# A change to a kernel

A Trainium2 kernel in Tile for eight cores. Each change is traced through the code before it is run; then its result is given, and at the end why.

## The inputs

From the reference program:

~~~python
D_MODEL = 2048
BATCH = 1
SEQ = 256
DEPTH = 1
RET_HEADS = 4
RET_HEAD_DIM = 256
RET_WIDTH = RET_HEADS * RET_HEAD_DIM
RET_CHUNK = 128
RET_ROPE_THETA = 10000.0
MOBA_HEADS = 8
MOBA_HEAD_DIM = 128
MOBA_WIDTH = MOBA_HEADS * MOBA_HEAD_DIM
MOBA_BLOCK = 256
MOBA_TOPK = 3
MOBA_Q_CHUNK = 64
ROPE_THETA = 500000.0
ROT_DIM = MOBA_HEAD_DIM // 4
D_FF = 5632
CONV_WIDTH = 3
EPS = 1e-6
IN_SIZES = (RET_WIDTH, RET_WIDTH, RET_WIDTH, RET_WIDTH,
            MOBA_WIDTH, MOBA_WIDTH, MOBA_WIDTH,
            D_MODEL, D_MODEL)
IN_TOTAL = sum(IN_SIZES)
kernel_name = "hybrid_retention_moba_convffn"
_drawn_inputs = setup_float32
def setup_float32(seed: int = 0) -> dict:
    key = jax.random.key(0)
    ks = jax.random.split(key, 14)
    f32 = jnp.float32
    def normal(k, shape, scale):
        return jax.random.normal(k, shape, f32) * scale
    def gain(k, shape):
        return 1.0 + 0.05 * jax.random.normal(k, shape, f32)
    return {
        "x": jax.random.normal(ks[0], (BATCH, SEQ, D_MODEL), f32),
        "attn_norm_w": gain(ks[1], (DEPTH, D_MODEL)),
        "w_in": normal(ks[2], (DEPTH, D_MODEL, IN_TOTAL), D_MODEL ** -0.5),
        "ret_norm_w": gain(ks[3], (DEPTH, RET_WIDTH)),
        "w_ret_up": normal(ks[4], (DEPTH, RET_WIDTH, D_MODEL), RET_WIDTH ** -0.5),
        "w_moba_up": normal(ks[5], (DEPTH, MOBA_WIDTH, D_MODEL), MOBA_WIDTH ** -0.5),
        "w_out": normal(ks[6], (DEPTH, D_MODEL, D_MODEL), D_MODEL ** -0.5),
        "ffn_norm_w": gain(ks[7], (DEPTH, D_MODEL)),
        "w_ffn_up": normal(ks[8], (DEPTH, D_MODEL, 2 * D_FF), D_MODEL ** -0.5),
        "conv_w": normal(ks[9], (DEPTH, CONV_WIDTH, 2 * D_FF), CONV_WIDTH ** -0.5),
        "conv_b": normal(ks[10], (DEPTH, 2 * D_FF), 0.01),
        "w_ffn_down": normal(ks[11], (DEPTH, D_FF, D_MODEL), D_FF ** -0.5),
        "final_norm_w": gain(ks[12], (D_MODEL,)),
    }
def setup_float32(seed=0):
    import zlib
    import numpy as np
    out = dict(_drawn_inputs(seed))
    spreads = {}
    factors = {'ret_norm_w': 3.491, 'conv_b': 8.0}
    for name, (base, spread) in spreads.items():
        noise = np.random.default_rng([zlib.crc32(name.encode()), seed]).standard_normal(out[name].shape)
        drawn = base * np.exp(spread * noise) if base else spread * noise
        out[name] = __import__('jax').numpy.asarray(drawn.astype(out[name].dtype))
    for name, factor in factors.items():
        out[name] = (out[name] * factor).astype(out[name].dtype)
    return out
def setup_inputs():
    return {k: jnp.asarray(v).astype(jnp.bfloat16) for k, v in setup_float32(0).items()}
~~~

## The kernel

This version passes the check below.

~~~python
import math
from contextlib import ExitStack
import ml_dtypes
import numpy as np
from concourse import bass, mybir
from concourse.libnrt import PhysicalAddress, logical_to_physical_core_id
from concourse.kernels.custom_comms.operand import DstId, remote_transfer
BF = mybir.dt.bfloat16
F32 = mybir.dt.float32
F16 = mybir.dt.float16
ACTF = mybir.ActivationFunctionType
ALU = mybir.AluOpType
AX = mybir.AxisListType
EPS = 1e-6
GROUPS = [list(range(8))]
CORES = ("core_a", "core_b", "hbm")
def input_shard_spec():
    return {
        "w_ret_up": (None, None, CORES),
        "w_moba_up": (None, None, CORES),
        "w_out": (None, None, CORES),
        "w_ffn_down": (None, CORES, None),
        "ret_norm_w": (None, CORES),
        "ffn_norm_w": (None, CORES),
        "final_norm_w": (CORES,),
    }
def _tables():
    pos = np.arange(256, dtype=np.float32)
    f = np.float32(10000.0) ** (-np.arange(0, 256, 2, dtype=np.float32) / np.float32(256))
    ang = (pos[:, None] * f[None, :]).T
    cos, sin = np.cos(ang).astype(np.float32), np.sin(ang).astype(np.float32)
    f2 = np.float32(500000.0) ** (-np.arange(0, 32, 2, dtype=np.float32) / np.float32(32))
    ang2 = (pos[:, None] * f2[None, :]).T
    c2, s2 = np.cos(ang2).astype(np.float32), np.sin(ang2).astype(np.float32)
    rotm = np.concatenate([np.concatenate([c2, c2], 0), np.concatenate([-s2, s2], 0)], 1)
    perm = np.zeros((32, 32), np.float32)
    for m in range(32):
        perm[(m + 16) % 32, m] = 1.0
    i = np.arange(128, dtype=np.float64)
    dec = np.zeros((4, 128, 256), np.float64)
    for h in range(4):
        lg = np.log1p(-np.exp2(-5.0 - h))
        d = i[None, :] - i[:, None]
        diag = np.where(d >= 0, np.exp(lg * np.maximum(d, 0)), 0.0)
        dec[h, :, 0:128] = diag
        dec[h, :, 128:256] = np.exp(lg * (128 + d))
    dec /= 16.0
    tri = np.where(i[None, :] <= i[:, None], 0.0, -1e30)
    return cos, sin, rotm.astype(np.float32), perm, dec.astype(np.float32).reshape(512, 256), tri
def _phys(arm):
    base = arm.logical - arm.logical % 8
    return [logical_to_physical_core_id(base + r, arm.node_id_4 & 1, trn_type="TRN2") for r in range(8)]
def kernel(tc, ins, outs):
    with ExitStack() as es:
        _body(es, tc, ins, outs[0])
def _body(es, tc, ins, out):
    nc = tc.nc
    sb = es.enter_context(tc.sbuf_pool(name="sb", bufs=1))
    big = es.enter_context(tc.sbuf_pool(name="big", bufs=1))
    tmp = es.enter_context(tc.sbuf_pool(name="tmp", bufs=2))
    psp = es.enter_context(tc.psum_pool(name="psp", bufs=8))
    PE, V, S, G, SP = nc.tensor, nc.vector, nc.scalar, nc.gpsimd, nc.sync
    ET = mybir.EngineType
    def T(name, shape, dt=BF):
        return sb.tile(shape, dt, name=name)
    def bank(name, shape, dt=F32):
        return psp.tile(shape, dt, name=name, tag="b")
    def after(inst, target):
        tc.add_manual_dep(inst.ins, target.ins.name, mybir.DependencyInfo(mybir.DependencyClass.Sync, mybir.DependencyReason.DATA))
    cos, sin, rotm, perm, dec, tri = _tables()
    eye = np.eye(128, dtype=np.float32)
    d_idb = nc.inline_tensor(np.concatenate([eye, tri], 1).astype(ml_dtypes.bfloat16), name="c_idb")
    d_rope = nc.inline_tensor((0.25 * np.concatenate([cos, sin], axis=1)).astype(np.float16), name="c_rope")
    d_rotm = nc.inline_tensor(rotm.astype(np.float16), name="c_rotm")
    d_perm = nc.inline_tensor(perm.astype(ml_dtypes.bfloat16), name="c_perm")
    d_dec = nc.inline_tensor((16.0 * dec).astype(np.float16), name="c_dec")
    x = ins["x"][0]
    w_in = ins["w_in"][0].rearrange("(k p) c -> p k c", p=128)
    w_up = ins["w_ffn_up"][0].rearrange("(k p) c -> p k c", p=128)
    Q1 = T("Q1", [128, 2, 256])
    K1 = T("K1", [128, 2, 256])
    VV = T("VV", [128, 2, 2, 128])
    RG = T("RG", [128, 2, 128])
    MQ = T("MQ", [128, 256])
    MK = T("MK", [128, 256])
    ag1r = T("ag1r", [128, 8, 256])
    ag1m = T("ag1m", [128, 8, 256])
    ag2 = [T(f"ag2_{t}", [128, 8, 2, 128]) for t in range(2)]
    ag3 = [T(f"ag3_{t}", [128, 8, 2, 128]) for t in range(2)]
    agss = T("agss", [128, 8, 2], F32)
    ag5s = [T(f"ag5s_{t}", [128, 8, 3], F32) for t in range(2)]
    shared = [Q1, K1, VV, RG, MQ, MK, ag1r, ag1m, *ag2, *ag3, agss, *ag5s]
    cc = es.enter_context(tc.collective(replica_groups=GROUPS, shared_outs=[t[:] for t in shared], sems=20))
    sems = list(cc.sems)
    es.enter_context(tc.manual_schedule(engines={ET.PE, ET.SP, ET.Activation, ET.DVE, ET.Pool}))
    wz = T("wz", [128, 128])
    V.memset(wz[:], 0.0)
    vt = T("vt", [19, 128])
    cvt = T("cvt", [8, 704])
    def warm(n):
        wm = bank("wm", [128, 128])
        for i in range(n):
            PE.matmul(wm[:], wz[:], wz[:], start=True, stop=True)
    warm(34)
    wact = T("wact", [128, 1], F32)
    S.activation(out=wact[:], in_=wz[:, 0:1], func=ACTF.Exp)
    pidv = V.partition_id()
    WIN = 3
    hist = []
    def load(out_, in_, hold=None, win=WIN):
        d = SP.dma_start(out=out_, in_=in_)
        if win and len(hist) >= win:
            after(d, hist[-win])
        if hold is not None:
            after(d, hold)
        hist.append(d)
        return d
    idt = T("idt", [128, 2, 128])
    idb, trib = idt[:, 0, :], idt[:, 1, :]
    SP.dma_start(out=idt[:], in_=d_idb[:, :].rearrange("p (a c) -> p a c", a=2))
    xs = big.tile([128, 2, 2048], BF, name="xs", tag="xs")
    for j in range(4):
        (S, SP, S, SP)[j].dma_start(
            out=xs[:, :, j * 512:(j + 1) * 512],
            in_=x.rearrange("(t p) d -> p t d", p=128)[:, :, j * 512:(j + 1) * 512],
        )
        if j == 1:
            SP.dma_start(out=vt[0:16, :], in_=ins["attn_norm_w"][0].rearrange("(k c) -> k c", c=128))
    pid = SP.partition_id()
    par = pid % 2
    wbig = big.tile([128, 3, 16, 256], BF, name="wbig", tag="wbig")
    w1, w2, w3 = wbig[:, 0], wbig[:, 1], wbig[:, 2]
    off = pid * 128 + par * 896
    def load_w(w, o):
        for j in range(4):
            ks = slice(4 * j, 4 * j + 4)
            load(w[:, ks, :], w_in[:, ks, bass.ds(o, 256)], win=None)
    load_w(w3, off + 4096)
    idf = T("idf", [128, 128], F32)
    V.tensor_copy(out=idf[:], in_=idb)
    rotm_t = T("rotm", [32, 2, 256], F16)
    S.dma_start(out=rotm_t[:], in_=d_rotm[:, :].rearrange("p (a t) -> p a t", a=2))
    prm = T("prm", [32, 32])
    S.dma_start(out=prm[:], in_=d_perm[:, :])
    load_w(w1, off)
    ropeh = T("ropeh", [128, 2, 256], F16)
    SP.dma_start(out=ropeh[:], in_=d_rope[:, :].rearrange("p (a t) -> p a t", a=2))
    load_w(w2, off + 2048)
    dect = T("dect", [128, 256], F16)
    SP.dma_start(out=dect[:], in_=d_dec[bass.ds((pid // 2) * 128, 128), :])
    wmv = T("wmv", [128, 16, 128])
    small = []
    wgr = T("wgr", [128, 16, 256])
    wgm = T("wgm", [128, 16, 256])
    small.append(lambda: SP.dma_start(out=vt[16:17, :], in_=ins["ret_norm_w"][:, :]))
    small.append(lambda: SP.dma_start(out=vt[17:19, :], in_=ins["ffn_norm_w"][0].rearrange("(k c) -> k c", c=128)))
    cw, cb = ins["conv_w"][0], ins["conv_b"]
    ca, cbo = pid * 704, pid * 704 + 5632
    xo = T("xo", [128, 2, 256])
    for s in range(4):
        row = (cw[s:s + 1] if s < 3 else cb)[0].rearrange("(h c) -> h c", h=2)
        small.append(lambda s=s, row=row: SP.dma_start(out=cvt[2 * s:2 * s + 2, :], in_=row[:, bass.ds(ca, 704)]))
    def smalls(n):
        for _ in range(min(n, len(small))):
            small.pop(0)()
    def stream(w, src, n):
        step = w.shape[1] // n
        for j in range(n):
            ks = slice(step * j, step * j + step)
            load(w[:, ks, :], src(ks))
            smalls(1)
    wmu = T("wmu", [128, 8, 256])
    wru = T("wru", [128, 8, 256])
    stream(wmv, lambda ks: w_in[:, ks, bass.ds(pid * 128 + 6144, 128)], 4)
    stream(wgr, lambda ks: w_in[:, ks, bass.ds(pid * 256 + 7168, 256)], 4)
    stream(wgm, lambda ks: w_in[:, ks, bass.ds(pid * 256 + 9216, 256)], 4)
    stream(wmu, lambda ks: ins["w_moba_up"][0].rearrange("(k p) c -> p k c", p=128)[:, ks, :], 2)
    stream(wru, lambda ks: ins["w_ret_up"][0].rearrange("(k p) c -> p k c", p=128)[:, ks, :], 2)
    smalls(99)
    onf = T("onf", [128, 128], F32)
    V.memset(onf[:], 1.0)
    onb = T("onb", [128, 1])
    V.memset(onb[:], 1.0)
    mhalf = T("mhalf", [128, 2], F32)
    V.memset(mhalf[:], -0.5)
    def bcast(dst, src, pattern="R p f -> S p R f", rearrange=False):
        sem = sems.pop(0)
        kw = {"rearrange" if rearrange else "repeat": pattern}
        inc = cc.remote_dma_broadcast_einops(dst, src, remote_sem=sem, **kw)
        trig = cc.last_trigger
        cc.wait_inc(sem, inc, acquire=[dst])
        return trig
    def pair_send(plan, acquire):
        sem = sems.pop(0)
        for arm in tc.SwitchCoreId([mybir.EngineType.Pool], n=128):
            ph = _phys(arm)
            me = arm.logical % 8
            trs, e = [], 0
            for other, dst, src, n in plan(me % 2):
                pa = PhysicalAddress.from_phys(ph[me ^ 1] if other else ph[me])
                trs.append(remote_transfer(
                    dst_ids=[DstId(rid=arm.pa.rid, pnc=pa.pnc)], dma_engine_mask=((1 << n) - 1) << e,
                    remote_sem=sem.sem, src=src, dst=dst))
                e += n
            cc.remote_dma_fused(trs)
        cc.wait_inc(sem, 16, acquire=acquire)
    def rsqrt(dst, ssum, scale, n):
        v = tmp.tile([128, n], F32, name="rsq_v", tag="rsq_v")
        V.tensor_scalar(out=v[:], in0=ssum, scalar1=scale, scalar2=EPS, op0=ALU.mult, op1=ALU.add)
        G.tensor_tensor(out=dst, in0=v[:], in1=mhalf[:, 0:n], op=ALU.pow)
    def diags(col):
        dgs = []
        for t in range(2):
            dg = tmp.tile([128, 128], F32, name="dg", tag="dg")
            V.tensor_scalar(out=dg[:], in0=idf[:], scalar1=col[:, t:t + 1], scalar2=None, op0=ALU.mult)
            dgs.append(dg)
        return dgs
    def bcast_rows(dgs, name):
        ps = bank(name, [128, 256])
        for t in range(2):
            PE.matmul(ps[:, t * 128:(t + 1) * 128], onf[:], dgs[t][:], start=True, stop=True)
        return ps
    pg = bank("pg", [128, 128], BF)
    gn = T("gn", [128, 16], F32)
    xT = big.tile([128, 16, 256], BF, name="xT", tag="xT")
    ss = T("ss", [128, 2, 2], F32)
    q3p = bank("q3p", [128, 2, 256])
    trs = []
    def transposes(j):
        tr = bank("tr", [128, 4, 256], BF)
        trs.append(tr)
        for kk in range(4):
            k = 4 * j + kk
            for t in range(2):
                PE.transpose(tr[:, kk, t * 128:(t + 1) * 128], xs[:, t, k * 128:(k + 1) * 128], idb)
        if j == 0:
            PE.transpose(pg[:, 0:16], vt[0:16, :], idt[0:16, 0, 0:16])
            V.tensor_copy(out=gn[:], in_=pg[:, 0:16])
    def evac(j, n):
        for kk in range(4):
            k = 4 * j + kk
            if kk >= n:
                S.activation(out=xT[:, k, :], in_=trs[j][:, kk, :], func=ACTF.Copy, scale=gn[:, k:k + 1])
            else:
                V.tensor_scalar(out=xT[:, k, :], in0=trs[j][:, kk, :], scalar1=gn[:, k:k + 1], scalar2=None, op0=ALU.mult)
    def squares(h, t):
        junk = tmp.tile([128, 1024], BF, name="junk", tag="junk", bufs=1)
        S.activation(out=junk[:], in_=xs[:, t, h * 1024:(h + 1) * 1024], func=ACTF.Square, accum_out=ss[:, t, h:h + 1])
    def proj_T(ps, w, j):
        for kk in range(4):
            k = 4 * j + kk
            for c in range(2):
                mm = PE.matmul(ps[:, c, :], w[:, k, c * 128:(c + 1) * 128], xT[:, k, :], start=(k == 0 and c == 0), stop=(k == 15 and c == 1))
        return mm
    def proj_N(ps, w, j):
        for kk in range(4):
            k = 4 * j + kk
            for t in range(2):
                PE.matmul(ps[:, t, :], xT[:, k, t * 128:(t + 1) * 128], w[:, k, :], start=(k == 0 and t == 0), stop=(k == 15 and t == 1))
    for j in range(4):
        transposes(j)
    for h in range(2):
        for t in range(2):
            squares(h, t)
    for j in range(4):
        evac(j, 4)
    for j in range(4):
        proj_T(q3p, w3, j)
    sst = T("sst", [128, 2], F32)
    V.tensor_reduce(out=sst[:], in_=ss[:], axis=AX.X, op=ALU.add)
    rstd = T("rstd", [128, 2], F32)
    rsqrt(rstd[:], sst[:], 1.0 / 2048, 2)
    dgs = diags(rstd)
    qs = T("qs", [32, 2, 256])
    S.activation(out=qs[:], in_=q3p[0:32], func=ACTF.Copy)
    q1p = bank("q1p", [128, 2, 256])
    proj_T(q1p, w1, 0)
    t3 = [big.tile([32, 2, 256], F32, name=f"t3{a}", tag=f"f2{a}") for a in "ab"]
    for c in range(2):
        V.tensor_tensor(out=t3[0][:, c, :], in0=q3p[0:32, c, :], in1=rotm_t[:, 0, :], op=ALU.mult)
    rsp = bcast_rows(dgs, "rsp")
    rsb = T("rsb", [128, 256], F32)
    S.activation(out=rsb[:], in_=rsp[:], func=ACTF.Copy)
    psw = bank("psw", [32, 2, 256])
    PE.matmul(psw[:], prm[:], qs[:], start=True, stop=True)
    for c in range(2):
        V.tensor_tensor(out=t3[1][:, c, :], in0=psw[:, c, :], in1=rotm_t[:, 1, :], op=ALU.mult)
    V.tensor_tensor(out=t3[0][:], in0=t3[0][:], in1=t3[1][:], op=ALU.add)
    qk3 = T("qk3", [128, 2, 256])
    for c in range(2):
        V.tensor_tensor(out=qk3[:, c, :], in0=q3p[:, c, :], in1=rsb[:], op=ALU.mult)
    for c in range(2):
        V.tensor_tensor(out=qk3[0:32, c, :], in0=t3[0][:, c, :], in1=rsb[0:32], op=ALU.mult)
    def plan3(p):
        d = MQ if p == 0 else MK
        return [(0, d[:], qk3[:, p], 8), (1, d[:], qk3[:, 1 - p], 8)]
    pair_send(plan3, [MQ[:], MK[:]])
    for j in range(1, 4):
        proj_T(q1p, w1, j)
    rp = big.tile([128, 2, 256], F32, name="rope", tag="rope")
    for a in range(2):
        V.tensor_tensor(out=rp[:, a, :], in0=ropeh[:, a, :], in1=rsb[:], op=ALU.mult)
    qk1 = T("qk1", [128, 2, 256])
    t1 = big.tile([128, 2, 256], F32, name="t1", tag="f2a")
    t2 = big.tile([128, 2, 256], F32, name="t2", tag="f2b")
    for c in range(2):
        V.tensor_tensor(out=t1[:, c, :], in0=q1p[:, c, :], in1=rp[:, 0, :], op=ALU.mult)
        V.tensor_tensor(out=t2[:, c, :], in0=q1p[:, 1 - c, :], in1=rp[:, 1, :], op=ALU.mult)
    V.tensor_tensor(out=qk1[:, 0, :], in0=t1[:, 0, :], in1=t2[:, 0, :], op=ALU.subtract)
    V.tensor_tensor(out=qk1[:, 1, :], in0=t1[:, 1, :], in1=t2[:, 1, :], op=ALU.add)
    V.tensor_copy(out=xo[:], in_=xs[:, :, bass.ds(pidv * 256, 256)])
    def plan1(p):
        d = Q1 if p == 0 else K1
        return [(0, d[:], qk1[:], 8), (1, d[:], qk1[:], 8)]
    pair_send(plan1, [Q1[:], K1[:]])
    w2p = bank("w2p", [128, 2, 256])
    proj_N(w2p, w2, 0)
    proj_N(w2p, w2, 1)
    ms = bank("ms", [128, 384])
    PE.matmul(ms[:, 0:128], MQ[:, 0:128], MK[:, 0:128], start=True, stop=False)
    PE.matmul(ms[:, 128:384], MQ[:, 128:256], MK[:], start=False, stop=False)
    PE.matmul(ms[:, 0:128], idb, trib, start=False, stop=False)
    PE.matmul(ms[:, 256:384], idb, trib, start=False, stop=True)
    mx = T("mx", [128, 2], F32)
    V.reduce_max(out=mx[:, 0:1], in_=ms[:, 0:128], axis=AX.X)
    V.reduce_max(out=mx[:, 1:2], in_=ms[:, 128:384], axis=AX.X)
    sc = 128.0 ** -0.5
    nmx = T("nmx", [128, 2], F32)
    V.tensor_scalar(out=nmx[:], in0=mx[:], scalar1=-sc, scalar2=None, op0=ALU.mult)
    pexp = big.tile([128, 384], F32, name="pexp", tag="f2b")
    sm = T("sm", [128, 2], F32)
    S.activation(out=pexp[:, 0:128], in_=ms[:, 0:128], func=ACTF.Exp, bias=nmx[:, 0:1], scale=sc, accum_out=sm[:, 0:1])
    S.activation(out=pexp[:, 128:384], in_=ms[:, 128:384], func=ACTF.Exp, bias=nmx[:, 1:2], scale=sc, accum_out=sm[:, 1:2])
    rsm = T("rsm", [128, 2], F32)
    V.reciprocal(out=rsm[:], in_=sm[:])
    pb = T("pb", [128, 384])
    V.tensor_scalar(out=pb[:, 0:128], in0=pexp[:, 0:128], scalar1=rsm[:, 0:1], scalar2=None, op0=ALU.mult)
    V.tensor_scalar(out=pb[:, 128:384], in0=pexp[:, 128:384], scalar1=rsm[:, 1:2], scalar2=None, op0=ALU.mult)
    proj_N(w2p, w2, 2)
    proj_N(w2p, w2, 3)
    w2s = T("w2s", [128, 2, 2, 128])
    for t in range(2):
        S.activation(out=w2s[:, :, t, :], in_=w2p[:, t, :].rearrange("p (h c) -> p h c", h=2), func=ACTF.Copy, scale=rstd[:, t:t + 1])
    def plan2(p):
        if p == 0:
            return [(0, VV[:], w2s[:], 8), (1, VV[:, 0], w2s[:, 1], 4), (1, VV[:, 1], w2s[:, 0], 4)]
        return [(0, RG[:], w2s[:, 1], 8), (1, RG[:], w2s[:, 0], 8)]
    pair_send(plan2, [VV[:], RG[:]])
    sp_ = bank("sp_", [128, 384])
    for c in range(2):
        PE.matmul(sp_[:, 0:256], K1[:, c, 0:128], Q1[:, c, :], start=(c == 0), stop=False)
    for c in range(2):
        PE.matmul(sp_[:, 256:384], K1[:, c, 128:256], Q1[:, c, 128:256], start=False, stop=(c == 1))
    sT = T("sT", [128, 384])
    V.tensor_tensor(out=sT[:, 0:256], in0=sp_[:, 0:256], in1=dect[:], op=ALU.mult)
    V.tensor_tensor(out=sT[:, 256:384], in0=sp_[:, 256:384], in1=dect[:, 0:128], op=ALU.mult)
    mvp = bank("mvp", [128, 2, 128])
    for k in range(16):
        for t in range(2):
            PE.matmul(mvp[:, t, :], xT[:, k, t * 128:(t + 1) * 128], wmv[:, k, :], start=(k == 0 and t == 0), stop=(k == 15 and t == 1))
    mv = T("mv", [128, 2, 128])
    for t in range(2):
        S.activation(out=mv[:, t, :], in_=mvp[:, t, :], func=ACTF.Copy, scale=rstd[:, t:t + 1])
    tg = {}
    def gates():
        for name, wt in (("gr", wgr), ("gm", wgm)):
            gp = bank(name + "p", [128, 2, 256])
            for k in range(16):
                for c in range(2):
                    PE.matmul(gp[:, c, :], wt[:, k, c * 128:(c + 1) * 128], xT[:, k, :], start=(k == 0 and c == 0), stop=(k == 15 and c == 1))
                    yield
            gs = T(name + "s", [128, 2, 256])
            for c in range(2):
                V.tensor_tensor(out=gs[:, c, :], in0=gp[:, c, :], in1=rsb[:], op=ALU.mult)
            th = T(name + "t", [128, 2, 256])
            S.activation(out=th[:], in_=gs[:], func=ACTF.Tanh, scale=0.5)
            tg[name] = th
    gen = gates()
    def fill(n):
        for _ in range(n):
            if next(gen, 1) is not None:
                break
    pT = bank("pT", [128, 384], BF)
    for i in range(3):
        PE.transpose(pT[:, i * 128:(i + 1) * 128], pb[:, i * 128:(i + 1) * 128], idb)
    pTs = T("pTs", [128, 384])
    V.tensor_copy(out=pTs[:], in_=pT[:])
    rth = T("rth", [128, 2, 128])
    S.activation(out=rth[:], in_=RG[:], func=ACTF.Tanh, scale=0.5)
    gsl = T("gsl", [128, 2, 128])
    V.scalar_tensor_tensor(out=gsl[:], in0=rth[:], scalar=1.0, in1=RG[:], op0=ALU.add, op1=ALU.mult)
    pv = bank("pv", [128, 32], BF)
    PE.transpose(pv[:, 0:19], vt[:], idt[0:19, 0, 0:19])
    vn = T("vn", [128, 3], F32)
    V.tensor_copy(out=vn[:], in_=pv[:, 16:19])
    rnh = T("rnh", [128, 1], F32)
    V.tensor_scalar(out=rnh[:], in0=vn[:, 0:1], scalar1=0.5, scalar2=None, op0=ALU.mult)
    op_ = bank("op_", [128, 2, 256])
    PE.matmul(op_[:, 0, :], sT[:, 0:128], VV[:, :, 0, :], start=True, stop=False)
    PE.matmul(op_[:, 1, :], sT[:, 128:256], VV[:, :, 0, :], start=False, stop=False)
    PE.matmul(op_[:, 1, :], sT[:, 256:384], VV[:, :, 1, :], start=False, stop=True)
    rss = T("rss", [128, 2], F32)
    for t in range(2):
        junk = tmp.tile([128, 1024], BF, name="junk", tag="junk", bufs=1)
        S.activation(out=junk[:, 0:256], in_=op_[:, t, :], func=ACTF.Square, accum_out=rss[:, t:t + 1])
    rr = T("rr", [128, 2], F32)
    rsqrt(rr[:], rss[:], 1.0 / 256, 2)
    og = T("og", [128, 2, 128])
    for t in range(2):
        V.scalar_tensor_tensor(out=og[:, t, :], in0=op_[:, t, 0:128], scalar=rr[:, t:t + 1], in1=gsl[:, t, :], op0=ALU.mult, op1=ALU.mult)
    om = bank("om", [128, 256])
    PE.matmul(om[:, 0:128], mv[:, 0, :], pTs[:, 0:128], start=True, stop=False)
    PE.matmul(om[:, 128:256], mv[:, 0, :], pTs[:, 128:256], start=False, stop=False)
    PE.matmul(om[:, 128:256], mv[:, 1, :], pTs[:, 256:384], start=False, stop=True)
    paym = T("paym", [128, 256])
    S.activation(out=paym[:], in_=om[:], func=ACTF.Copy)
    bcast(ag1m[:], paym[:])
    fill(12)
    cvp = bank("cvp", [128, 64], BF)
    for i in range(5):
        PE.transpose(cvp[:, 8 * i:8 * i + 8], cvt[:, i * 128:(i + 1) * 128], idt[0:8, 0, 0:8])
    PE.transpose(cvp[0:64, 40:48], cvt[:, 640:704], idt[0:8, 0, 0:8])
    PE.transpose(cvp[:, 48:56], cvt[:, 576:704], idt[0:8, 0, 0:8])
    vc = T("vc", [128, 11, 4], F32)
    cvv = cvp[:, 0:56].rearrange("p (i s h) -> p i s h", s=4, h=2)
    for h in range(2):
        half = 0.5 if h == 0 else 1.0
        V.tensor_scalar(out=vc[:, 5 * h:5 * h + 5, :], in0=cvv[:, 0:5, :, h], scalar1=half, scalar2=None, op0=ALU.mult)
        V.tensor_scalar(out=vc[64 * h:64 * h + 64, 10, :], in0=cvv[64 * h:64 * h + 64, 5 + h, :, h], scalar1=half, scalar2=None, op0=ALU.mult)
    xop = bank("xop", [128, 2, 256], BF)
    for c in range(2):
        for t in range(2):
            PE.transpose(xop[:, c, t * 128:(t + 1) * 128], xo[:, t, c * 128:(c + 1) * 128], idb)
    xoT = T("xoT", [128, 2, 256])
    S.activation(out=xoT[:], in_=xop[:], func=ACTF.Copy)
    xoW = T("xoW", [128, 2, 256])
    hfw = T("hfw", [128, 2], F32)
    V.tensor_scalar(out=hfw[:], in0=vn[:, 1:3], scalar1=0.5, scalar2=None, op0=ALU.mult)
    for c in range(2):
        V.tensor_scalar(out=xoW[:, c, :], in0=xop[:, c, :], scalar1=vn[:, 1 + c:2 + c], scalar2=None, op0=ALU.mult)
    fill(14)
    ogp = bank("ogp", [128, 256], BF)
    for t in range(2):
        PE.transpose(ogp[:, t * 128:(t + 1) * 128], og[:, t, :], idb)
    payr = T("payr", [128, 256])
    V.tensor_scalar(out=payr[:], in0=ogp[:], scalar1=rnh[:], scalar2=None, op0=ALU.mult)
    g1r = bcast(ag1r[:], payr[:])
    fill(99)
    wo = T("wo", [128, 16, 256])
    wu = T("wu", [128, 16, 1472])
    for j in range(2):
        ks = slice(8 * j, 8 * j + 8)
        load(wo[:, ks, :], ins["w_out"][0].rearrange("(k p) c -> p k c", p=128)[:, ks, :], hold=g1r)
    def load_u(c0, c1, n, holds):
        holds = list(holds)
        for h, o in ((0, ca), (1, cbo)):
            for j in range(n):
                ks = slice(16 // n * j, 16 // n * (j + 1))
                load(wu[:, ks, 768 * h + c0:768 * h + c1], w_up[:, ks, bass.ds(o + c0, c1 - c0)], hold=holds.pop(0) if holds else None)
    mg = [T(f"mg{t}", [128, 2, 128]) for t in range(2)]
    h2 = []
    def up_mm(name, w, src, tk):
        ps = [bank(name, [128, 128]) for _ in range(2)]
        for c in range(2):
            for k in range(8):
                PE.matmul(ps[c][:], w[:, k, c * 128:(c + 1) * 128], src[:, k, tk], start=(k == 0), stop=(k == 7))
        return ps
    for t in range(2):
        tk = slice(t * 128, (t + 1) * 128)
        um = up_mm("um", wmu, ag1m, tk)
        a2 = tmp.tile([128, 2, 128], F32, name="a2", tag="a2")
        for c in range(2):
            V.scalar_tensor_tensor(out=a2[:, c, :], in0=tg["gm"][:, c, tk], scalar=1.0, in1=um[c][:], op0=ALU.add, op1=ALU.mult)
        ur = up_mm("ur", wru, ag1r, tk)
        a1 = tmp.tile([128, 2, 128], F32, name="a1", tag="a1")
        for c in range(2):
            V.scalar_tensor_tensor(out=a1[:, c, :], in0=tg["gr"][:, c, tk], scalar=1.0, in1=ur[c][:], op0=ALU.add, op1=ALU.mult)
            last = V.tensor_tensor(out=mg[t][:, c, :], in0=a1[:, c, :], in1=a2[:, c, :], op=ALU.add)
        h2.append(last)
        bcast(ag2[t][:], mg[t][:], "R p c f -> S p R c f")
    warm(12)
    x1 = [T(f"x1_{t}", [128, 2, 128], F32) for t in range(2)]
    x1w = [T(f"x1w{t}", [128, 2, 128]) for t in range(2)]
    ssx = T("ssx", [128, 2], F32)
    sxp = bank("sxp", [128, 2])
    h3 = []
    sqs = []
    for t in range(2):
        tk = slice(t * 128, (t + 1) * 128)
        yo = [bank("yo", [128, 128]) for _ in range(2)]
        for c in range(2):
            for k in range(16):
                PE.matmul(yo[c][:], wo[:, k, c * 128:(c + 1) * 128], ag2[t][:, k // 2, k % 2, :], start=(k == 0), stop=(k == 15))
            last = V.scalar_tensor_tensor(out=x1w[t][:, c, :], in0=yo[c][:], scalar=hfw[:, c:c + 1], in1=xoW[:, c, tk], op0=ALU.mult, op1=ALU.add)
        h3.append(last)
        for c in range(2):
            V.scalar_tensor_tensor(out=x1[t][:, c, :], in0=yo[c][:], scalar=0.5, in1=xoT[:, c, tk], op0=ALU.mult, op1=ALU.add)
        bcast(ag3[t][:], x1w[t][:], "R p c f -> S p R c f")
        sq = tmp.tile([128, 2, 128], BF, name="sq", tag="sq")
        S.activation(out=sq[:], in_=x1[t][:], func=ACTF.Square)
        sqs.append(sq)
    for t in range(2):
        for c in range(2):
            PE.matmul(sxp[:, t:t + 1], sqs[t][:, c, :], onb[:], start=(t == 0 and c == 0), stop=(t == 1 and c == 1))
    hs = V.tensor_copy(out=ssx[:], in_=sxp[:])
    g3s = bcast(agss[:], ssx[:])
    load_u(0, 256, 4, [None, None, h2[0], h2[1], h2[1], h3[0], hs])
    load_u(256, 704, 4, [])
    wd = big.tile([128, 6, 2048], BF, name="wd", tag="wbig")
    wdn = ins["w_ffn_down"][0]
    for k in range(5):
        load(wd[:, k, :], wdn[k * 128:(k + 1) * 128, :])
    load(wd[0:64, 5, :], wdn[640:704, :])
    fwb = T("fwb", [128, 256])
    SP.dma_start(out=fwb[:], in_=ins["final_norm_w"][:].partition_broadcast(128))
    s3 = T("s3", [128, 2], F32)
    r3 = T("r3", [128, 2], F32)
    r3b = T("r3b", [128, 256], F32)
    def norm3():
        V.tensor_reduce(out=s3[:], in_=agss[:].rearrange("p r t -> p t r"), axis=AX.X, op=ALU.add)
        rsqrt(r3[:], s3[:], 1.0 / 2048, 2)
        r3p = bcast_rows(diags(r3), "r3p")
        V.tensor_copy(out=r3b[:], in_=r3p[:])
    act = T("act", [128, 6, 256])
    def ffn_mm(lhs, up, t):
        for k in range(16):
            PE.matmul(up[:, t * 128:(t + 1) * 128], lhs(k), ag3[t][:, k // 2, k % 2, :], start=(k == 0), stop=(k == 15))
    post = []
    done = set()
    def finish(i):
        if i >= 0 and i not in done:
            done.add(i)
            post[i][2]()
    def ffn_post(up, idx, kind, k, late):
        u = tmp.tile([128, 258], BF, name="u", tag="u", bufs=3)
        cv = lambda s: vc[:, idx, s:s + 1]
        y = tmp.tile([128, 256], F32, name="y", tag="y", bufs=3)
        V.memset(u[:, 0:2], 0.0)
        if post:
            post[-1][0]()
        if late:
            finish(len(post) - 2)
            post[-1][1]()
            if post[-1][3] == "b":
                finish(len(post) - 1)
        V.tensor_tensor(out=u[:, 2:258], in0=up[:], in1=r3b[:], op=ALU.mult)
        S.activation(out=y[:], in_=u[:, 2:258], func=ACTF.Identity, bias=cv(3), scale=cv(2))
        if post and not late:
            post[-1][1]()
            finish(len(post) - 2)
        st = {}
        def tap1():
            V.scalar_tensor_tensor(out=y[:], in0=u[:, 1:257], scalar=cv(1), in1=y[:], op0=ALU.mult, op1=ALU.add)
        def tap0():
            o = y
            if kind != "a":
                o = st["z"] = tmp.tile([128, 256], BF, name="z", tag="z", bufs=2)
            n = 64 if kind == "t" else 0
            if kind != "b":
                V.scalar_tensor_tensor(out=y[0:n or 128], in0=u[0:n or 128, 0:256], scalar=cv(0)[0:n or 128], in1=y[0:n or 128], op0=ALU.mult, op1=ALU.add)
                th = st["th"] = tmp.tile([128, 256], F32, name="th", tag="th", bufs=2)
                S.activation(out=th[0:n or 128], in_=y[0:n or 128], func=ACTF.Tanh)
            if kind != "a":
                V.scalar_tensor_tensor(out=o[n:128], in0=u[n:128, 0:256], scalar=cv(0)[n:128], in1=y[n:128], op0=ALU.mult, op1=ALU.add)
        def fin_():
            n = 64 if kind == "t" else 128
            if kind != "b":
                g = gs_[k] = tmp.tile([128, 256], BF, name="g", tag="g", bufs=5)
                V.scalar_tensor_tensor(out=g[0:n], in0=st["th"][0:n], scalar=1.0, in1=y[0:n], op0=ALU.add, op1=ALU.mult)
            if kind != "a":
                V.tensor_tensor(out=act[0:n, k, :], in0=gs_[k][0:n], in1=st["z"][128 - n:128], op=ALU.mult)
        post.append((tap1, tap0, fin_, kind))
    def flush():
        finish(len(post) - 2)
        post[-1][0]()
        post[-1][1]()
        finish(len(post) - 1)
    def lhs_of(i, h):
        return lambda k: wu[:, k, 768 * h + i * 128:768 * h + (i + 1) * 128]
    gs_ = {}
    first = [bank("up", [128, 256]) for _ in range(4)]
    for t in range(2):
        for i in range(2):
            ffn_mm(lhs_of(i, 0), first[i], t)
    norm3()
    G.tensor_copy(out=wu[:, :, 704:768], in_=wu[:, :, 1408:1472])
    for i in range(2):
        ffn_post(first[i], i, "a", i, False)
    for i in range(2):
        for t in range(2):
            ffn_mm(lhs_of(i, 1), first[2 + i], t)
        ffn_post(first[2 + i], 5 + i, "b", i, False)
    for kind, i in (("a", 2), ("a", 3), ("a", 4), ("b", 2), ("b", 3), ("t", 5), ("b", 4)):
        up = bank("up", [128, 256])
        for t in range(2):
            ffn_mm(lhs_of(i, kind == "b"), up, t)
        ffn_post(up, {"a": i, "b": 5 + i, "t": 10}[kind], kind, i, (kind, i) != ("a", 2))
    flush()
    W = (192, 64)
    O = (0, 192)
    sndb = big.tile([128, 2, 2048], BF, name="sndb", tag="xs")
    otb = big.tile([128, 2, 8, 256], BF, name="otb", tag="xT")
    fin = T("fin", [128, 2], F32)
    fs = T("fs", [128, 2, 3], F32)
    V.memset(fs[:, :, 2:3], 256 * EPS)
    x2w = big.tile([128, 2, 256], BF, name="x2w", tag="rope")
    wdv = wd[:].rearrange("p k (s f) -> p k s f", s=8)
    KO = (0, 1, 2, 3, 5, 4)
    def part(buf, u):
        return buf[:, 8 * O[u]:8 * O[u] + 8 * W[u]].rearrange("p (s f) -> p s f", s=8)
    rs4 = [[part(ag2[t][:].rearrange("p r c f -> p (r c f)"), u) for u in range(2)] for t in range(2)]
    ag5 = [[part(a[:].rearrange("p r f -> p (r f)"), u) for u in range(2)] for a in (ag1r, ag1m)]
    def down(t, us):
        tk = slice(t * 128, (t + 1) * 128)
        grp = []
        for u in us:
            n = 4 if u else 2
            grp += [(u, s0, n, bank("dp", [128, n, W[u]])) for s0 in range(0, 8, n)]
        for ks in (KO[:4], KO[4:]):
            for i, (u, s0, n, dp) in enumerate(grp):
                for k in ks:
                    p = 128 if k < 5 else 64
                    PE.matmul(dp[:], act[0:p, k, tk], wdv[0:p, k, s0:s0 + n, O[u]:O[u] + W[u]], start=(k == 0), stop=(k == KO[-1]))
                if len(ks) > 1 and i == 1:
                    yield 0
        yield 1
        for u in us:
            dst = part(sndb[:, t], u)
            for i, (u_, s0, n, dp) in enumerate(grp):
                if u_ != u:
                    continue
                if i % 2 == 0:
                    V.tensor_copy(out=dst[:, s0:s0 + n], in_=dp[:])
                else:
                    S.activation(out=dst[:, s0:s0 + n], in_=dp[:], func=ACTF.Copy)
            bcast(rs4[t][u], dst, "R p S f -> S p R f", rearrange=True)
    def gather(t, u):
        w, o = W[u], O[u]
        x2 = bank("x2", [128, w])
        for c in range(2):
            lo, hi = max(o, c * 128), min(o + w, c * 128 + 128)
            if lo < hi:
                PE.matmul(x2[:, lo - o:hi - o], x1[t][:, c, :], idf[:, lo - c * 128:hi - c * 128], start=(lo == o), stop=False)
        for r in range(8):
            PE.matmul(x2[:], idb, rs4[t][u][:, r, :], start=False, stop=(r == 7))
        junk = tmp.tile([128, 1024], BF, name="junk", tag="junk", bufs=1)
        if u == 1:
            S.activation(out=junk[:, 0:w], in_=x2[:], func=ACTF.Square, accum_out=fs[:, t, u:u + 1])
        last = V.scalar_tensor_tensor(out=x2w[:, t, o:o + w], in0=x2[:], scalar=2048.0 ** 0.5, in1=fwb[:, o:o + w], op0=ALU.mult, op1=ALU.mult)
        if u == 0:
            S.activation(out=junk[:, 0:w], in_=x2[:], func=ACTF.Square, accum_out=fs[:, t, u:u + 1])
        else:
            bcast(ag5s[t][:], fs[:, t, :])
        bcast(ag5[t][u], x2w[:, t, o:o + w])
        return last
    def store(t):
        fsum = T(f"fsum{t}", [128, 1], F32)
        V.tensor_reduce(out=fsum[:], in_=ag5s[t][:].rearrange("p r o -> p (r o)"), axis=AX.X, op=ALU.add)
        f = fin[:, t:t + 1]
        G.tensor_tensor(out=f, in0=fsum[:], in1=mhalf[:, 0:1], op=ALU.pow)
        S.activation(out=otb[:, t, 0:2, 0:192], in_=ag5[t][0][:, 0:2], func=ACTF.Copy, scale=f)
        V.tensor_scalar(out=otb[:, t, 2:8, 0:192], in0=ag5[t][0][:, 2:8], scalar1=f, scalar2=None, op0=ALU.mult)
        V.tensor_scalar(out=otb[:, t, :, 192:256], in0=ag5[t][1], scalar1=f, scalar2=None, op0=ALU.mult)
    def write(t, hold=None):
        d = SP.dma_start(out=out[0, t * 128:(t + 1) * 128, :], in_=otb[:, t].rearrange("p s f -> p (s f)"))
        if hold is not None:
            after(d, hold)
    for _ in down(0, (0, 1)):
        pass
    d10 = down(1, (0,))
    next(d10)
    gather(0, 0)
    gather(0, 1)
    for _ in d10:
        pass
    for _ in down(1, (1,)):
        pass
    store(0)
    gather(1, 0)
    x5 = gather(1, 1)
    write(0, x5)
    store(1)
    write(1)
~~~

## The check

Each version is built for the chip and then run in the instruction-level simulator with its race detector on. The run must end, and the outputs must be finite and agree with the reference within bounds. A version can fail by a data race, a semaphore race, a deadlock, NaN or inf, wrong values, a read of memory that it has not written, or a refusal by the build. The simulator fills memory that was never written with NaN and refuses most reads of bytes that still belong to an earlier tile. Tile gives a tile its slot at its first write; tiles of one tag take their slots in the order in which the code first writes them, while other ready work may be reordered; a deadlock over slots is found when the kernel is built. The race detector takes semaphore waits and drains, with what follows from them, as order. Queue order serves between TensorE's matmuls and transposes, except in the row-tile case below; on another engine it does not order a compute instruction's write after an earlier compute instruction's read, whatever the distance. It also counts as data races, when nothing orders them, two engines on one PSUM bank and 32-partition quadrant, reads included; two matmuls from different row tiles of one tiling mode into one bank and quadrant; and two Pool instructions in which different Q7 cores both read or both write the same 16 partitions, the cores being counted from each operand's start partition. A wait on an engine's compute instruction covers its earlier compute instructions. Most reads of SBUF or PSUM bytes last written under another tensor's name are refused, padding included.

## Change 1, to the kernel above

~~~diff
--- before.py
+++ after.py
@@ -3,7 +3,7 @@
 import ml_dtypes
 import numpy as np
 from concourse import bass, mybir
-from concourse.libnrt import PhysicalAddress, logical_to_physical_core_id
+from concourse.libnrt import PhysicalAddress, get_dma_mask_from_physical, logical_to_physical_core_id
 from concourse.kernels.custom_comms.operand import DstId, remote_transfer
 BF = mybir.dt.bfloat16
 F32 = mybir.dt.float32
@@ -90,6 +90,8 @@
     agss = T("agss", [128, 8, 2], F32)
     ag5s = [T(f"ag5s_{t}", [128, 8, 3], F32) for t in range(2)]
     shared = [Q1, K1, VV, RG, MQ, MK, ag1r, ag1m, *ag2, *ag3, agss, *ag5s]
+    for t in range(2):
+        G.memset(ag5s[t][:], 1.0)
     cc = es.enter_context(tc.collective(replica_groups=GROUPS, shared_outs=[t[:] for t in shared], sems=20))
     sems = list(cc.sems)
     es.enter_context(tc.manual_schedule(engines={ET.PE, ET.SP, ET.Activation, ET.DVE, ET.Pool}))
@@ -504,7 +506,7 @@
             PE.matmul(sxp[:, t:t + 1], sqs[t][:, c, :], onb[:], start=(t == 0 and c == 0), stop=(t == 1 and c == 1))
     hs = V.tensor_copy(out=ssx[:], in_=sxp[:])
     g3s = bcast(agss[:], ssx[:])
-    load_u(0, 256, 4, [None, None, h2[0], h2[1], h2[1], h3[0], hs])
+    load_u(0, 256, 4, [h2[0], h2[1], h2[1], h3[0], hs])
     load_u(256, 704, 4, [])
     wd = big.tile([128, 6, 2048], BF, name="wd", tag="wbig")
     wdn = ins["w_ffn_down"][0]
@@ -522,6 +524,8 @@
         r3p = bcast_rows(diags(r3), "r3p")
         V.tensor_copy(out=r3b[:], in_=r3p[:])
     act = T("act", [128, 6, 256])
+    G.memset(act[64:128, 5, :], 0.0)
+    G.memset(wd[64:128, 5, :], 0.0)
     def ffn_mm(lhs, up, t):
         for k in range(16):
             PE.matmul(up[:, t * 128:(t + 1) * 128], lhs(k), ag3[t][:, k // 2, k % 2, :], start=(k == 0), stop=(k == 15))
@@ -579,16 +583,21 @@
         return lambda k: wu[:, k, 768 * h + i * 128:768 * h + (i + 1) * 128]
     gs_ = {}
     first = [bank("up", [128, 256]) for _ in range(4)]
-    for t in range(2):
-        for i in range(2):
-            ffn_mm(lhs_of(i, 0), first[i], t)
+    def first_mm(h, ts):
+        for t_ in ts:
+            for k0 in range(0, 16, 4):
+                for i in range(2):
+                    for t in t_:
+                        for k in range(k0, k0 + 4):
+                            PE.matmul(first[2 * h + i][:, t * 128:(t + 1) * 128], lhs_of(i, h)(k), ag3[t][:, k // 2, k % 2, :],
+                                      start=(k == 0 and t == 0), stop=(k == 15 and t == 1))
+    first_mm(0, ((0,), (1,)))
     norm3()
     G.tensor_copy(out=wu[:, :, 704:768], in_=wu[:, :, 1408:1472])
     for i in range(2):
         ffn_post(first[i], i, "a", i, False)
+    first_mm(1, ((0, 1),))
     for i in range(2):
-        for t in range(2):
-            ffn_mm(lhs_of(i, 1), first[2 + i], t)
         ffn_post(first[2 + i], 5 + i, "b", i, False)
     for kind, i in (("a", 2), ("a", 3), ("a", 4), ("b", 2), ("b", 3), ("t", 5), ("b", 4)):
         up = bank("up", [128, 256])
@@ -609,7 +618,23 @@
     def part(buf, u):
         return buf[:, 8 * O[u]:8 * O[u] + 8 * W[u]].rearrange("p (s f) -> p s f", s=8)
     rs4 = [[part(ag2[t][:].rearrange("p r c f -> p (r c f)"), u) for u in range(2)] for t in range(2)]
-    ag5 = [[part(a[:].rearrange("p r f -> p (r f)"), u) for u in range(2)] for a in (ag1r, ag1m)]
+    ag5 = (ag1r, ag1m)
+    def gather_send(trs, acquire):
+        sem = sems.pop(0)
+        for arm in tc.SwitchCoreId([mybir.EngineType.Pool], n=128):
+            me = arm.logical % 8
+            ph = _phys(arm)
+            pa = PhysicalAddress.from_phys(ph[0])
+            mask = min(get_dma_mask_from_physical(a, ph[0]) for a in ph)
+            engines = [i for i in range(16) if mask >> i & 1]
+            fused = []
+            for dst, src, n in trs(me):
+                fused.append(remote_transfer(
+                    dst_ids=[DstId(rid=arm.pa.rid, pnc=pa.pnc)], dma_engine_mask=sum(1 << engines.pop() for _ in range(n)),
+                    remote_sem=sem.sem, src=src, dst=dst))
+            cc.remote_dma_fused(fused)
+            if me == 0:
+                cc.wait_inc(sem, 64, acquire=acquire)
     def down(t, us):
         tk = slice(t * 128, (t + 1) * 128)
         grp = []
@@ -619,8 +644,7 @@
         for ks in (KO[:4], KO[4:]):
             for i, (u, s0, n, dp) in enumerate(grp):
                 for k in ks:
-                    p = 128 if k < 5 else 64
-                    PE.matmul(dp[:], act[0:p, k, tk], wdv[0:p, k, s0:s0 + n, O[u]:O[u] + W[u]], start=(k == 0), stop=(k == KO[-1]))
+                    PE.matmul(dp[:], act[:, k, tk], wdv[:, k, s0:s0 + n, O[u]:O[u] + W[u]], start=(k == 0), stop=(k == KO[-1]))
                 if len(ks) > 1 and i == 1:
                     yield 0
         yield 1
@@ -647,20 +671,20 @@
         if u == 1:
             S.activation(out=junk[:, 0:w], in_=x2[:], func=ACTF.Square, accum_out=fs[:, t, u:u + 1])
         last = V.scalar_tensor_tensor(out=x2w[:, t, o:o + w], in0=x2[:], scalar=2048.0 ** 0.5, in1=fwb[:, o:o + w], op0=ALU.mult, op1=ALU.mult)
+        src = x2w[:, t, o:o + w]
         if u == 0:
             S.activation(out=junk[:, 0:w], in_=x2[:], func=ACTF.Square, accum_out=fs[:, t, u:u + 1])
+            gather_send(lambda me: [(ag5[t][:, me, o:o + w], src, 8)], [ag5[t][:]])
         else:
-            bcast(ag5s[t][:], fs[:, t, :])
-        bcast(ag5[t][u], x2w[:, t, o:o + w])
+            gather_send(lambda me: [(ag5[t][:, me, o:o + w], src, 6), (ag5s[t][:, me], fs[:, t, :], 2)], [ag5[t][:], ag5s[t][:]])
         return last
     def store(t):
         fsum = T(f"fsum{t}", [128, 1], F32)
         V.tensor_reduce(out=fsum[:], in_=ag5s[t][:].rearrange("p r o -> p (r o)"), axis=AX.X, op=ALU.add)
         f = fin[:, t:t + 1]
         G.tensor_tensor(out=f, in0=fsum[:], in1=mhalf[:, 0:1], op=ALU.pow)
-        S.activation(out=otb[:, t, 0:2, 0:192], in_=ag5[t][0][:, 0:2], func=ACTF.Copy, scale=f)
-        V.tensor_scalar(out=otb[:, t, 2:8, 0:192], in0=ag5[t][0][:, 2:8], scalar1=f, scalar2=None, op0=ALU.mult)
-        V.tensor_scalar(out=otb[:, t, :, 192:256], in0=ag5[t][1], scalar1=f, scalar2=None, op0=ALU.mult)
+        S.activation(out=otb[:, t, 0:2], in_=ag5[t][:, 0:2], func=ACTF.Copy, scale=f)
+        V.tensor_scalar(out=otb[:, t, 2:8], in0=ag5[t][:, 2:8], scalar1=f, scalar2=None, op0=ALU.mult)
     def write(t, hold=None):
         d = SP.dma_start(out=out[0, t * 128:(t + 1) * 128, :], in_=otb[:, t].rearrange("p s f -> p (s f)"))
         if hold is not None:
@@ -671,11 +695,12 @@
     next(d10)
     gather(0, 0)
     gather(0, 1)
+    next(d10)
+    store(0)
     for _ in d10:
         pass
     for _ in down(1, (1,)):
         pass
-    store(0)
     gather(1, 0)
     x5 = gather(1, 1)
     write(0, x5)
~~~

### Trace

1. The hunks in order.
- Import: adds `get_dma_mask_from_physical`.
- Two Pool memsets of `ag5s[t]`, [128, 8, 3] fp32, before the collective.
- `load_u` holds lose two leading `None`s.
- Pool memsets of `act[64:128, 5, :]` and `wd[64:128, 5, :]`.
- `first_mm` replaces eight `ffn_mm` calls on the four `first` banks.
- `ag5` becomes whole `ag1r`, `ag1m`; `gather_send` is new and waits for 64 on core 0 only.
- `down` contracts 128 rows for k=5.
- `gather` sends through `gather_send`; `store` scales two blocks instead of three.
- `store(0)` moves before the remainder of `d10`.

2. Holds. The list is now `[h2[0], h2[1], h2[1], h3[0], hs]` for eight loads. Could SP wait on something that needs a later load? `h2` needs `wmu` and `wru`, `h3[0]` needs `wo`, and `hs` needs `x1` and `onb`. All of these were loaded earlier in SP's order. No cycle arises, and the holds guard no bytes of `wu`.

3. `first_mm` flags. For h=0, t=0 runs k 0..3 on banks 0 and 1, then k 4..7, up to 15; start is set only at k=0, t=0. At t=1, k=0 has start off. The PSUM page of the Trainium skill says `first_mm` clears the bits of the whole 2 KiB bank over the written quadrants, and a matmul without it overwrites where the bit is clear. Columns 128:256 are therefore overwritten first, then summed.
For h=1 the order is k0=0: i=0, t=0, k 0..3, then t=1, k 0..3, then i=1, and the last trip ends with k=15, t=1, where stop is set. One start per bank, no second start in an open group. Each output is 256 fp32 columns, 1 KiB, in one bank. First writes run first[0], first[1], r3p, first[2], first[3], as the code's order was before. This closes well.

4. Contraction of k=5. Rows 64..127 of `act[:, 5, :]` come from the zero memset, rows 0..63 from `act[0:n, k, :]` with n=64 for kind "t", k=5. `wd[0:64, 5]` comes from the load and `wd[64:128, 5]` from the memset. Both factors are written, under their own names. Values are right: the added products are 0·0.

5. Those two memsets on Pool, looked at with their neighbours. Their operands start at partition 64. The check counts Q7 cores from each operand's start partition, so core 0 writes 64..79, core 1 writes 80..95, core 2 writes 96..111, core 3 writes 112..127. Both memsets agree with each other.

The Pool work before them: `rsqrt(rr[:], ...)` writes 128 partitions with cores 0..7. V reads `rr` for `og`, and the trigger of `g3s` on Pool needs `ssx`, which V wrote later. So that pow is ordered before the memsets through V.

The Pool work after them: `norm3()` calls `rsqrt(r3[:], s3[:], 1.0 / 2048, 2)`, ending in `G.tensor_tensor(out=dst, in0=v[:], in1=mhalf[:, 0:n], op=ALU.pow)`. Its output starts at partition 0, so core 4 writes 64..79, core 5 writes 80..95, core 6 writes 96..111, core 7 writes 112..127. These are different cores from the memsets', writing the same groups of 16 partitions.

6. Is there a wait between them? The pow waits on V's `v`. That V instruction follows the reduce of `agss`, which waits for the broadcast's arrival, issued before the memsets. Nothing V waited on by then is a Pool instruction later than the memsets. `act`'s first V write comes in the later `fin_` calls, and PE reads `act` and `wd` only in `down`. No byte is shared between the memset outputs and `r3`, so no data dependency makes a semaphore there.
Queue order gives nothing: the GPSIMD page of the Trainium skill says consecutive Pool instructions are no barrier between the Q7 cores, since each core starts the next as soon as its own share is finished. The following `G.tensor_copy(out=wu[:, :, 704:768], ...)` also writes all 128 partitions from start 0, and waits on `wu` loads. By the check's wording this pair counts as a data race. Whether the detector also asks for common bytes is not printed.

7. `gather_send` counts. Per core, u=0 sends one transfer with 8 engines; u=1 sends 6 + 2. Eight cores give 64 on core 0, matching `cc.wait_inc(sem, 64, ...)`; the pair sends likewise count 8 + 8 = 16. Each call has its own semaphore. Used: 3 pair, 2 ag1, 2 ag2, 2 ag3, 1 agss, 4 rs4, 4 gathers, 18 of 20. The engine pops need eight bits in `mask`; the body of `get_dma_mask_from_physical` is not printed.

8. Does a remote write into core 0's `ag1r` overtake its `ur` reads? A sender's `x2` needs `rs4` from core 0, sent after core 0's `down`, hence after its `mg` and those matmuls. Ordered. The same chain covers the `ag5s` memset: later Pool results were waited on by V, and a wait on a compute instruction covers earlier compute instructions.

9. Other cores read `ag5[t]` and `ag5s[t]` without a wait. `ag1r` and `ag1m` still hold gathered bf16 values, and `ag5s` holds 1.0, so the sum is 24 and the power is finite. Their `out` would not be the result; which core's output is compared is not printed, though the 1.0 fill shows that core 0 is meant. No unwritten bytes are read.

10. `store(0)` order. `d10` yields at i=1 in the first pass, again at i=1 in the second, then yields 1. `next(d10)` twice is legal. V on core 0 waits for sends that each core issued before; those need only `rs4[0]`, sent earlier by all. No hang. `ag5[t][:, 0:2]` and `2:8` cover all 256 columns, and shapes match `otb`.

11. Weighing. Values, flags, counts and liveness hold. The one place left open is the pair of Pool memsets starting at partition 64 beside `norm3`'s pow at start 0: different Q7 cores write partitions 64..127 with no data dependency between them. Under the check's words that is met on every schedule, before the final gather. A data race is forecast, with doubt about whether the detector demands common bytes and about which core's output is compared.

Verdict before the run: it fails with a data race (chance of passing: 42 in 100).

### Result

The version passed the check.

## Why change 1 passed

A near version read memory that it had not written, or went out of bounds:

~~~text
concourse.bass_interp.WorkerFailure: Worker process crashed during simulation: 2 (exit code 1), 3 (exit code 1), 4 (exit code 1), 5 (exit code 1), 6 (exit code 1), 7 (exit code 1), 8 (exit code 1)
Worker 2 raised RuntimeError: Attempt to read data for sbuf tensor ag5s_0_119 (id: 19) accessed memory that's uninitialized
(The other workers' errors are in this exception's `raised`, and on stderr.)
~~~

From that version to this one:

~~~diff
--- before.py
+++ after.py
@@ -91,4 +91,6 @@
     ag5s = [T(f"ag5s_{t}", [128, 8, 3], F32) for t in range(2)]
     shared = [Q1, K1, VV, RG, MQ, MK, ag1r, ag1m, *ag2, *ag3, agss, *ag5s]
+    for t in range(2):
+        G.memset(ag5s[t][:], 1.0)
     cc = es.enter_context(tc.collective(replica_groups=GROUPS, shared_outs=[t[:] for t in shared], sems=20))
     sems = list(cc.sems)
~~~

The riskiest place is core 0 as the only receiver. Every destination in `gather_send` is `ph[0]`, and only `if me == 0:` announces the 64, yet `store` runs on all eight cores. By default `cc.wait_inc` only declares that a semaphore will gain a count and executes nothing. Arms may announce different totals, and the join pads the others up to the largest, so this does not hang the other cores.

Those cores then read buffers that no gather send filled. `ag5[t]` is `ag1r` or `ag1m`, which earlier broadcasts had written under that name. `ag5s[t]` has no other writer there. The near version's message says so: worker 2 read `ag5s_0_119` uninitialized, and workers 2 to 8 crashed. The seven are likely the cores other than core 0.

`G.memset(ag5s[t][:], 1.0)` supplies those bytes: 24 ones sum to 24, whose -0.5 power is finite. The rule is the check's ban on unwritten reads.

On core 0 the memset must precede the arrivals. Pool's later `pow` for `rr` is waited for by `og`, which feeds `payr`, the `ag1r` broadcast and finally the peers' gather sends. A wait on an engine's compute instruction covers its earlier compute instructions, so the memset cannot overwrite them.

On a chip. No chip run of this version is shown, and a pass in the simulator leaves that open.

The trace in hindsight. Steps 5 and 6 produced the wrong forecast. They paired `G.memset(act[64:128, 5, :], 0.0)` and the `wd` memset with the `pow` of `norm3()`, counted different Q7 cores on partitions 64 to 127, and called the pair a data race by the check's wording; step 11 then held it to be met on every schedule.

The core count is right. The assumption that likely failed was that nothing orders the pair; step 6 itself found that "No byte is shared" and left open whether the detector asks for common bytes. The memsets write `act` and `wd`, and the `pow` writes `r3`. The check's clause names the same 16 partitions without saying whether bytes must be common, and the GPSIMD page's warning is about reading what another core wrote. That clause counts such pairs only when nothing orders them, so a wait that step 6 did not find is the likely reason for silence; the pass does not prove it.

Step 9 said the other cores read "without a wait". That is false: a reader after the join waits for the largest count over the arms, and the join pads the other cores' arms up to it. Its finding that the 1.0 fill keeps their sum finite was right. Step 2 counts `x1` and `onb` among the things SP loaded; V writes both, which leaves its conclusion of no cycle standing.

To carry over. When an all-core gather becomes a send to one core while every core still runs the consumer, check for each received buffer who writes it locally on the other cores, and that this fill is ordered before the arrivals on the receiver.
